# Reordering ScalarE and VectorE work so the background expert lots start earlier in the project and merge steps

A Trainium2 kernel in raw Bass, reviewed for correctness before it was run.

## The reference

~~~python
import jax, jax.numpy as jnp
from jax import lax
import numpy as np
D_MODEL = 1024
BATCH = 1
SEQ = 1024
DEPTH = 1
DEC_BATCH = 1
DEC_SEQ = 32
PAST_LEN = 1024
CHUNK = 64
N_META = 16
HEAD_DIM = 64
FOX_HEADS = 8
SB_HEADS = 8
FOX_WIDTH = FOX_HEADS * HEAD_DIM
SB_WIDTH = SB_HEADS * HEAD_DIM
Q_BLOCK = 128
NORM_EPS = 1e-6
MASK_VALUE = -1e30
PEER_HEADS = 8
PEER_N_KEYS = 128
PEER_N_EXPERTS = PEER_N_KEYS * PEER_N_KEYS
PEER_DK = 256
PEER_HALF = PEER_DK // 2
PEER_TOPK = 16
PEER_BLOCK = 256
IN_SIZES = (FOX_WIDTH, FOX_WIDTH, FOX_WIDTH, FOX_HEADS, SB_WIDTH, SB_WIDTH, SB_WIDTH, D_MODEL, D_MODEL)
IN_WIDTH = sum(IN_SIZES)
SPLIT_POINTS = tuple(int(s) for s in np.cumsum(IN_SIZES)[:-1])
kernel_name = "gated_fox_stickbreak_peer_stream_step"
def rms_norm(x, g):
    xf = x.astype(jnp.float32)
    y = xf * lax.rsqrt(jnp.mean(xf * xf, axis=-1, keepdims=True) + NORM_EPS)
    return (y * g.astype(jnp.float32)).astype(x.dtype)
def sweep_query_blocks(block_fn, q_arrays, q_pos):
    lq = q_pos.shape[0]
    blk = min(Q_BLOCK, lq)
    nb = -(-lq // blk)
    pad = nb * blk - lq
    def to_blocks(a):
        a = jnp.pad(a, [(0, 0), (0, pad)] + [(0, 0)] * (a.ndim - 2))
        a = a.reshape(a.shape[0], nb, blk, *a.shape[2:])
        return jnp.moveaxis(a, 1, 0)
    blocks = tuple(to_blocks(a) for a in q_arrays)
    pos = jnp.pad(q_pos, (0, pad), constant_values=-1).reshape(nb, blk)
    out = lax.map(lambda args: block_fn(args[0], *args[1]), (pos, blocks))
    out = jnp.moveaxis(out, 0, 1)
    return out.reshape(out.shape[0], nb * blk, *out.shape[3:])[:, :lq]
def fox_attention(q, c_q, k, v, c_k, q_pos, k_pos):
    scale = HEAD_DIM ** -0.5
    ck_t = jnp.transpose(c_k, (0, 2, 1))
    def block(qpos, qb, cqb):
        s = jnp.einsum('bqhd,bkhd->bhqk', qb, k).astype(jnp.float32) * scale
        s = s + (jnp.transpose(cqb, (0, 2, 1))[..., None] - ck_t[:, :, None, :])
        valid = k_pos[None, :] <= qpos[:, None]
        p = jax.nn.softmax(jnp.where(valid, s, MASK_VALUE), axis=-1)
        return jnp.einsum('bhqk,bkhd->bqhd', p.astype(v.dtype), v)
    return sweep_query_blocks(block, (q, c_q), q_pos)
def stick_breaking_attention(q, k, v, q_pos, k_pos):
    scale = HEAD_DIM ** -0.5
    def block(qpos, qb):
        z = jnp.einsum('bqhd,bkhd->bhqk', qb, k).astype(jnp.float32) * scale
        valid = k_pos[None, :] < qpos[:, None]
        m = jnp.where(valid, jax.nn.log_sigmoid(-z), 0.0)
        tail = lax.cumsum(m, axis=3, reverse=True) - m
        a = jnp.where(valid, jnp.exp(jax.nn.log_sigmoid(z) + tail), 0.0)
        return jnp.einsum('bhqk,bkhd->bqhd', a.astype(v.dtype), v)
    return sweep_query_blocks(block, (q,), q_pos)
def token_mixers(n, fox_k_past, fox_v_past, fox_logf_past, sb_k_past, sb_v_past,
                 w_in, b_forget, fox_q_norm, fox_k_norm, w_o_fox, w_o_sb, w_out):
    bsz, lq, _ = n.shape
    past = fox_k_past.shape[1]
    proj = n @ w_in
    fq, fk, fv, ff, sq, sk, sv, ga, gb = jnp.split(proj, SPLIT_POINTS, axis=-1)
    heads = lambda t, h: t.reshape(bsz, lq, h, HEAD_DIM)
    fq = rms_norm(heads(fq, FOX_HEADS), fox_q_norm)
    fk = rms_norm(heads(fk, FOX_HEADS), fox_k_norm)
    fv = heads(fv, FOX_HEADS)
    logf = jax.nn.log_sigmoid((ff + b_forget).astype(jnp.float32))
    sq, sk, sv = heads(sq, SB_HEADS), heads(sk, SB_HEADS), heads(sv, SB_HEADS)
    q_pos = past + jnp.arange(lq, dtype=jnp.int32)
    k_pos = jnp.arange(past + lq, dtype=jnp.int32)
    fk_all = jnp.concatenate([fox_k_past.astype(fk.dtype), fk], axis=1)
    fv_all = jnp.concatenate([fox_v_past.astype(fv.dtype), fv], axis=1)
    c = jnp.cumsum(jnp.concatenate([fox_logf_past.astype(jnp.float32), logf], axis=1), axis=1)
    sk_all = jnp.concatenate([sb_k_past.astype(sk.dtype), sk], axis=1)
    sv_all = jnp.concatenate([sb_v_past.astype(sv.dtype), sv], axis=1)
    o_fox = fox_attention(fq, c[:, past:], fk_all, fv_all, c, q_pos, k_pos)
    o_sb = stick_breaking_attention(sq, sk_all, sv_all, q_pos, k_pos)
    y_fox = o_fox.reshape(bsz, lq, FOX_WIDTH) @ w_o_fox
    y_sb = o_sb.reshape(bsz, lq, SB_WIDTH) @ w_o_sb
    merged = jax.nn.sigmoid(ga) * y_fox + jax.nn.sigmoid(gb) * y_sb
    return merged @ w_out, (fk, fv, logf, sk, sv)
def peer_ffn(n, w_peer_q, sub_keys_1, sub_keys_2, expert_u, expert_v):
    shape = n.shape
    x = n.reshape(-1, D_MODEL)
    t = x.shape[0]
    blk = min(PEER_BLOCK, t)
    nb = -(-t // blk)
    xb = jnp.pad(x, ((0, nb * blk - t), (0, 0))).reshape(nb, blk, D_MODEL)
    def block(xt):
        q = (xt @ w_peer_q).reshape(blk, PEER_HEADS, 2, PEER_HALF)
        s1 = jnp.einsum('thc,nc->thn', q[:, :, 0], sub_keys_1).astype(jnp.float32)
        s2 = jnp.einsum('thc,nc->thn', q[:, :, 1], sub_keys_2).astype(jnp.float32)
        v1, i1 = lax.top_k(s1, PEER_TOPK)
        v2, i2 = lax.top_k(s2, PEER_TOPK)
        cand = (v1[..., :, None] + v2[..., None, :]).reshape(blk, PEER_HEADS, PEER_TOPK * PEER_TOPK)
        sc, ci = lax.top_k(cand, PEER_TOPK)
        e1 = jnp.take_along_axis(i1, ci // PEER_TOPK, axis=-1)
        e2 = jnp.take_along_axis(i2, ci % PEER_TOPK, axis=-1)
        eidx = e1 * PEER_N_KEYS + e2
        g = jax.nn.softmax(sc, axis=-1)
        act = jax.nn.gelu(jnp.einsum('thkd,td->thk', expert_u[eidx], xt), approximate=False)
        w = (g * act.astype(jnp.float32)).astype(expert_v.dtype)
        return jnp.einsum('thk,thkd->td', w, expert_v[eidx])
    out = lax.map(block, xb).reshape(nb * blk, D_MODEL)[:t]
    return out.reshape(shape).astype(n.dtype)
def layer_forward(x, fox_k_past, fox_v_past, fox_logf_past, sb_k_past, sb_v_past,
                  norm_mix, w_in, b_forget, fox_q_norm, fox_k_norm, w_o_fox, w_o_sb, w_out,
                  norm_ffn, w_peer_q, sub_keys_1, sub_keys_2, expert_u, expert_v):
    y, rows = token_mixers(rms_norm(x, norm_mix), fox_k_past, fox_v_past, fox_logf_past,
                           sb_k_past, sb_v_past, w_in, b_forget, fox_q_norm, fox_k_norm,
                           w_o_fox, w_o_sb, w_out)
    h = x + y
    out = h + peer_ffn(rms_norm(h, norm_ffn), w_peer_q, sub_keys_1, sub_keys_2, expert_u, expert_v)
    return out, rows
def run_stack(x, past_of_layer, weights):
    rows = []
    for layer in range(DEPTH):
        x, r = layer_forward(x, *past_of_layer(layer), *(p[layer] for p in weights))
        rows.append(r)
    new_rows = tuple(jnp.stack(list(col), axis=0) for col in zip(*rows))
    return x, new_rows
def setup_inputs(seed: int = 0) -> dict:
    key = jax.random.key(seed)
    ks = jax.random.split(key, 24)
    nrm = lambda k, shape, s=1.0: jax.random.normal(k, shape, jnp.float32) * s
    cache_len = N_META + PAST_LEN
    return {
        "x_prompt": nrm(ks[0], (BATCH, SEQ, D_MODEL)),
        "x_sample": nrm(ks[1], (DEC_BATCH, DEC_SEQ, D_MODEL)),
        "cache_fox_k": nrm(ks[2], (DEPTH, DEC_BATCH, cache_len, FOX_HEADS, HEAD_DIM)),
        "cache_fox_v": nrm(ks[3], (DEPTH, DEC_BATCH, cache_len, FOX_HEADS, HEAD_DIM)),
        "cache_fox_logf": jax.nn.log_sigmoid(2.0 + nrm(ks[4], (DEPTH, DEC_BATCH, cache_len, FOX_HEADS), 0.5)),
        "cache_sb_k": nrm(ks[5], (DEPTH, DEC_BATCH, cache_len, SB_HEADS, HEAD_DIM)),
        "cache_sb_v": nrm(ks[6], (DEPTH, DEC_BATCH, cache_len, SB_HEADS, HEAD_DIM)),
        "meta_tokens": nrm(ks[7], (N_META, D_MODEL)),
        "norm_mix": 1.0 + nrm(ks[8], (DEPTH, D_MODEL), 0.02),
        "w_in": nrm(ks[9], (DEPTH, D_MODEL, IN_WIDTH), D_MODEL ** -0.5),
        "b_forget": 2.0 + nrm(ks[10], (DEPTH, FOX_HEADS), 0.1),
        "fox_q_norm": 1.0 + nrm(ks[11], (DEPTH, HEAD_DIM), 0.02),
        "fox_k_norm": 1.0 + nrm(ks[12], (DEPTH, HEAD_DIM), 0.02),
        "w_o_fox": nrm(ks[13], (DEPTH, FOX_WIDTH, D_MODEL), FOX_WIDTH ** -0.5),
        "w_o_sb": nrm(ks[14], (DEPTH, SB_WIDTH, D_MODEL), SB_WIDTH ** -0.5),
        "w_out": nrm(ks[15], (DEPTH, D_MODEL, D_MODEL), D_MODEL ** -0.5),
        "norm_ffn": 1.0 + nrm(ks[16], (DEPTH, D_MODEL), 0.02),
        "w_peer_q": nrm(ks[17], (DEPTH, D_MODEL, PEER_HEADS * PEER_DK), D_MODEL ** -0.5),
        "peer_sub_keys_1": nrm(ks[18], (DEPTH, PEER_N_KEYS, PEER_HALF), PEER_HALF ** -0.5),
        "peer_sub_keys_2": nrm(ks[19], (DEPTH, PEER_N_KEYS, PEER_HALF), PEER_HALF ** -0.5),
        "expert_u": nrm(ks[20], (DEPTH, PEER_N_EXPERTS, D_MODEL), D_MODEL ** -0.5),
        "expert_v": nrm(ks[21], (DEPTH, PEER_N_EXPERTS, D_MODEL), PEER_HEADS ** -0.5),
    }
def reference(x_prompt, x_sample, cache_fox_k, cache_fox_v, cache_fox_logf, cache_sb_k, cache_sb_v,
              meta_tokens, norm_mix, w_in, b_forget, fox_q_norm, fox_k_norm, w_o_fox, w_o_sb, w_out,
              norm_ffn, w_peer_q, peer_sub_keys_1, peer_sub_keys_2, expert_u, expert_v):
    weights = (norm_mix, w_in, b_forget, fox_q_norm, fox_k_norm, w_o_fox, w_o_sb, w_out,
               norm_ffn, w_peer_q, peer_sub_keys_1, peer_sub_keys_2, expert_u, expert_v)
    bsz = x_prompt.shape[0]
    dt = x_prompt.dtype
    meta = jnp.broadcast_to(meta_tokens.astype(dt)[None], (bsz, N_META, D_MODEL))
    x_full = jnp.concatenate([meta, x_prompt], axis=1)
    empty_fox = jnp.zeros((bsz, 0, FOX_HEADS, HEAD_DIM), dt)
    empty_logf = jnp.zeros((bsz, 0, FOX_HEADS), jnp.float32)
    empty_sb = jnp.zeros((bsz, 0, SB_HEADS, HEAD_DIM), dt)
    prompt_past = lambda layer: (empty_fox, empty_fox, empty_logf, empty_sb, empty_sb)
    y_full, (fk_p, fv_p, fl_p, sk_p, sv_p) = run_stack(x_full, prompt_past, weights)
    y_prompt = y_full[:, N_META:]
    sample_past = lambda layer: (cache_fox_k[layer], cache_fox_v[layer], cache_fox_logf[layer],
                                 cache_sb_k[layer], cache_sb_v[layer])
    y_sample, (fk_s, fv_s, fl_s, sk_s, sv_s) = run_stack(x_sample, sample_past, weights)
    return (y_prompt, y_sample, fk_p, fv_p, fl_p, sk_p, sv_p, fk_s, fv_s, fl_s, sk_s, sv_s)
_drawn_inputs = setup_inputs
def setup_inputs(seed=0):
    import zlib
    import numpy as np
    out = dict(_drawn_inputs(seed))
    spreads = {}
    factors = {'cache_fox_logf': 74.27,
     'norm_mix': 2.693,
     'fox_q_norm': 5.33,
     'fox_k_norm': 3.129,
     'norm_ffn': 4.852}
    for name, (base, spread) in spreads.items():
        noise = np.random.default_rng([zlib.crc32(name.encode()), seed]).standard_normal(out[name].shape)
        drawn = base * np.exp(spread * noise) if base else spread * noise
        out[name] = __import__('jax').numpy.asarray(drawn.astype(out[name].dtype))
    for name, factor in factors.items():
        out[name] = (out[name] * factor).astype(out[name].dtype)
    return out
~~~

## The kernel before

This version passed the check below.

Parts that the change does not touch are left out, as marked.

~~~python
from contextlib import ExitStack
import concourse.bass as bass
from concourse import mybir
F32 = mybir.dt.float32
F32R = mybir.dt.float32r
BF16 = mybir.dt.bfloat16
U32 = mybir.dt.uint32
ALU = mybir.AluOpType
ACT = mybir.ActivationFunctionType
AX = mybir.AxisListType
P = 128
D = 1024
KD = D // P
HEADS = 8
DH = 64
WID = HEADS * DH
META = 16
NP = META + 1024
NS = 32
PAST = META + 1024
KS = PAST + NS
T = NP + NS
TILES = -(-T // P)
LAST = T - (TILES - 1) * P
SAMPLES = TILES - 1
EPS = 1e-6
MASK = -1e30
KINDS = 2
BANK = 512
START = 1
NK = 128
TOPK = 16
WIDE = 3
NARROW = 4
CELLS = WIDE * TOPK + (TOPK - WIDE) * NARROW
PAIRS = HEADS // 2
PW = 2 * DH
LOT = 4
NU = 10
ND = 4
LOTS = NK // LOT
WAVES = (((0, 1),), ((2, 3),), ((4, 5),), ((6, 7),), ((8,),))
CHUNKS = 16
NW = 4
CW = 4 * BANK
ARENA = 22640
# ... lines 47 to 72 left out
QK = (0, 1, 3, 4)
COLS = 10
NT = 4
SCRATCH = ("q_fox", "k_fox", None, "q_sb", "k_sb")
NEW = [(0, 1, SAMPLES), (2, 3, 4), (5, 6, 7), (), ()]
ABREAST = 3
SHARE = {"project": 1.4, "attend": 0.8, "outputs": 0.7, "y": 1.3, "merged": 0.7, "h": 1.3, "norm": 0.7, "turned": 0.7,
         "queries": 0.9, "halves": 0.9, "experts": 0.75}
LEFT = 16
ON_VECTOR = {"project": 4, "y": 4, "h": 4, "outputs": 2, "merged": 2, "norm": 2, "turned": 2, "queries": 2, "halves": 0, "experts": 0,
             "samples": 1}
class Projections:
    def __init__(self):
# ... lines 86 to 90 left out
        for g, tiles in enumerate(NEW):
# ... lines 92 to 111 left out
            self.all_normed.append(normed)
            self.all_s.append(list(slots))
            self.all_t.append(list(banks))
    def slot(self, g, c, ti):
        return c % 2 * len(NEW[g]) + ti
    def bank(self, g, c, ti):
        return (c * len(NEW[g]) + ti) % 4
    def behind(self, g, c, ti):
        n = c * len(NEW[g]) + ti - 4
        return self.staged[g, n // len(NEW[g]), n % len(NEW[g])] if n >= 0 else None
def keys_of(t):
    return META + (t + 1) * P if t != SAMPLES else KS
# ... lines 124 to 130 left out
class Plan:
    def __init__(self):
        self.units, self.pairs, self.cks = [], [], []
        self.first, self.end, self.first_pair = [], [], []
        for g, subs in enumerate(WAVES):
            self.first_pair.append(len(self.pairs))
            self.first.append(len(self.units))
            for sub in subs:
                for hp in range(PAIRS):
# ... lines 140 to 145 left out
                    self.pairs.append((g, sub, hp))
            self.end.append(len(self.units))
        kinds = [u[-1] for u in self.units]
        self.kind_no = [kinds[:n].count(kinds[n]) for n in range(len(kinds))]
# ... lines 150 to 172 left out
        self.tiles = [sum(subs, ()) for subs in WAVES]
        self.lots, self.kind_of = {}, {}
        for g in range(1, len(WAVES)):
            steps = [(("project", g, c), "project", SHARE["project"] * len(NEW[g]) / 2) for c in range(COLS if NEW[g] else 0)]
            steps += [(("attend", g, s), "attend", SHARE["attend"]) for s in range(self.end[g] - self.first[g])]
            steps += [(("merge", g, s), name[0], SHARE[name[0]]) for s, name in enumerate(merge_steps(self.tiles[g]))]
            first = self.tiles[g - 1][0] * LOTS
            count = self.tiles[g][0] * LOTS - first - (0 if g < len(WAVES) - 1 else LEFT)
            total, done = sum(w for _, _, w in steps), 0
            for step, kind, w in steps:
                a = first + int(done * count / total + 1e-6)
                done += w
                self.lots[step] = range(a, first + int(done * count / total + 1e-6))
                for b in self.lots[step]:
                    self.kind_of[b] = kind if g < len(WAVES) - 1 else "samples"
        self.rest = range(SAMPLES * LOTS - LEFT, ALL_SLOTS // LOT)
    def on_dve(self, k):
        j = k
        kind = self.kind_of.get(k // LOT)
        if kind in ON_VECTOR:
            return j % LOT < ON_VECTOR[kind]
        return j % LOT == 0 or (j % LOT == 1 and j // LOT % 2 == 1)
def merge_steps(tiles):
    steps = [("outputs",), ("y", 0), ("y", 1), ("merged",), ("h", 0), ("h", 1), ("norm",), ("turned",)]
    picks = [(hp, ti) for hp in range(PAIRS) for ti in range(len(tiles))]
    for h in range(HEADS):
        ready = [x for x in picks[:1] if x[0] < h // 2]
        steps.append(("queries", h, ready[0] if ready else None))
        picks = picks[len(ready):]
    steps += [("halves", x) for x in picks]
    return steps + [("experts", ti, part) for ti in range(len(tiles)) for part in range(EXPERT_PARTS)]
EXPERT_PARTS = 5
ALL_SLOTS = (TILES - 1) * NK + NK // 4
def tile_of(k):
    return min(k // NK, SAMPLES)
def slots_to(t):
    return (t + 1) * NK if t < SAMPLES else ALL_SLOTS
def stream(nc, io, dram, keep, consts):
    plan = Plan()
    proj = Projections()
    cq = keep["cq"]
    ident, ident_b, masks, iota16 = consts["ident"], consts["ident_b"], consts["masks"], consts["iota16"]
    iota16_b = consts["iota16_b"]
    slots = ALL_SLOTS
    dve_slots = [sum(plan.on_dve(i) for i in range(k)) for k in range(slots + 1)]
    pe_slots = [k - n for k, n in enumerate(dve_slots)]
    with ExitStack() as ctx:
        sb = lambda n, s, d=F32: ctx.enter_context(nc.sbuf_tensor(n, s, d))
        sem = lambda n: ctx.enter_context(nc.semaphore(n))
        uv = [sb(f"uv{i}", [P, 2, D]) for i in range(NU)]
        nr = [sb(f"nr{i}", [P, D]) for i in range(3)]
        held = [sb(f"held{i}", [P, D]) for i in range(2)]
        diag = [sb(f"diag{i}", [P, P]) for i in range(ND)]
        rows_u = sb("rows_u", [P, 4, NK], U32)
# ... lines 227 to 314 left out
        pv = ctx.enter_context(nc.psum_tensor("pv", [P, D], F32))
        pb = ctx.enter_context(nc.psum_tensor("pb", [P, 6, BANK], F32))
# ... lines 317 to 388 left out
        def wait_chunk_used(eng, n):
# ... lines 390 to 398 left out
            c -= 2 * COLS
            first, nt = plan.tiles[g][0], len(plan.tiles[g])
            if c >= 8:
                eng.wait_ge(q_ready, wave_heads(g) + c - 7)
            elif c % 2 == 0:
                eng.wait_ge(chunk_used, used + COLS + c // 2 + 1)
            elif c < 4:
                eng.wait_ge(y_ready, 2 * first + (c // 2 + 1) * nt)
            else:
                eng.wait_ge(h_ready, 2 * first + (c // 2 - 1) * nt)
        with nc.Block() as block:
            @block.sync
            def _(sp):
# ... lines 412 to 475 left out
                def store_forget(g):
# ... lines 477 to 483 left out
                    else:
                        sp.dma_start(dram["c_p"][:, 0:META + 2 * P], ct[:, 1:1 + META + 2 * P]).then_inc(c_stored, 16)
                        sp.dma_start(dram["c_s"], cs).then_inc(c_stored, 16)
                def project(g):
                    if not g:
                        sp.dma_start(g_mix[:], io["norm_mix"]).then_inc(small_in, 16)
# ... lines 490 to 525 left out
                for g, tiles in enumerate(plan.tiles):
# ... lines 527 to 531 left out
                    for i, pair in enumerate(plan.pairs):
                        if pair[0] == g:
# ... lines 534 to 536 left out
                            load_ck(2 * i + 1)
                    sp.wait_ge(o_out, plan.end[g])
                    for c in range(NW):
                        load_chunk(g, c)
# ... lines 541 to 601 left out
            def _(pe):
# ... lines 603 to 670 left out
                def attend(g):
                    n0, units = plan.first[g], plan.end[g] - plan.first[g]
                    for s in range(-2, units + 2):
# ... lines 674 to 680 left out
                        if 0 <= s < units:
                            beside(("attend", g, s))
                def merge(g):
                    tiles = plan.tiles[g]
                    nt = len(tiles)
                    width = sum(query_rows(t) for t in tiles)
                    chunk = lambda c: chunk_no(g, 2 * COLS + c)
                    def turn_outputs():
                        pe.wait_ge(o_out, plan.end[g])
                        for ti, t in enumerate(tiles):
                            r = query_rows(t)
# ... lines 692 to 737 left out
                    def turn_normed():
                        for ti, t in enumerate(tiles):
# ... lines 740 to 745 left out
                            mm.then_inc(n_turned, 1)
                    def queries(h):
                        n = chunk(8 + h)
                        if h == 0:
# ... lines 750 to 773 left out
                    for s, step in enumerate(merge_steps(tiles)):
                        if step[0] == "outputs":
                            turn_outputs()
                        elif step[0] == "y":
                            project_outputs(step[1])
                        elif step[0] == "merged":
                            turn_merged()
                        elif step[0] == "h":
                            project_merged(step[1])
                        elif step[0] == "turned":
                            turn_normed()
                        elif step[0] == "queries":
                            h = step[1]
                            queries(h)
                            if h:
                                scores_of(h - 1)
                            if h == HEADS - 1:
                                scores_of(h)
                        beside(("merge", g, s))
                def project(g):
                    tiles = NEW[g]
                    def forget():
# ... lines 796 to 800 left out
                    def column_half(c, half):
# ... lines 802 to 804 left out
                        for ti, t in enumerate(tiles):
                            r = rows_of(t)
                            if half == 0 and proj.behind(g, c, ti):
                                pe.wait_ge(staged, proj.behind(g, c, ti))
                            for f in range(4):
                                mm = nc.tensor.matmul(pb[0:r, proj.bank(g, c, ti), :], x_turned(ti, half * 4 + f, r), w[:, f, :],
# ... lines 811 to 846 left out
                    for c in range(COLS):
# ... lines 848 to 853 left out
                        if c == 4:
                            turn_logs()
                        elif c == 6:
                            turn_sums()
                        beside(("project", g, c))
                for g in range(len(WAVES)):
                    if NEW[g]:
                        project(g)
                    else:
                        pe.wait_ge(s_used, banks_before(g))
# ... lines 864 to 868 left out
                    attend(g)
                    merge(g)
                for b in plan.rest:
                    background(b - 1)
# ... lines 873 to 875 left out
            def _(act):
# ... lines 877 to 925 left out
                    nc.scalar.activation(o[k][ti][0:r, h * DH:(h + 1) * DH], po[0:r], ACT.Copy,
                                         scale=1.0 if k else stat[0:r, i % 2, 2:3]).then_inc(o_out, 1)
                def diagonals(b):
                    act.wait_ge(weighted, b + 1)
                    for k in range(b * LOT, (b + 1) * LOT):
                        if plan.on_dve(k):
                            continue
                        n = pe_slots[k]
                        if n >= ND:
                            act.wait_ge(valued, n - ND + 1)
                        nc.scalar.activation(diag[n % ND][:], ident[:], ACT.Copy,
                                             scale=wgt[b % 2][:, k % LOT:k % LOT + 1]).then_inc(diag_made, 1)
                def gelus(b):
                    act.wait_ge(dotted, (b + 1) * LOT)
                    if b >= 2:
                        act.wait_ge(weighted, b - 1)
                    nc.scalar.activation(gel[b % 2][:], dots[b % 2][:], ACT.Gelu).then_inc(gelu, 1)
                def ahead(step):
                    for b in list(plan.lots.get(step, ()))[:1]:
                        if b:
                            diagonals(b - 1)
                def behind(step):
                    for i, b in enumerate(plan.lots.get(step, ())):
                        if i:
                            diagonals(b - 1)
                        gelus(b)
                def attend(g):
                    n0, units = plan.first[g], plan.end[g] - plan.first[g]
                    nc.scalar.preload_act_table_set("natural_log_exp_and_others")
                    for s in range(-2, units + 2):
                        inside = 0 <= s < units
                        if 0 <= s + 1 < units:
                            magnitudes(n0 + s + 1)
                        if inside:
                            ahead(("attend", g, s))
                        if 0 < s <= units:
                            turn_out(n0 + s - 1)
                        if inside:
                            probabilities(n0 + s)
                        if s >= 2:
                            take_output(n0 + s - 2)
                        if inside:
                            behind(("attend", g, s))
                            if plan.lots.get(("attend", g, s), ()):
                                nc.scalar.preload_act_table_set("natural_log_exp_and_others")
                def merge(g):
                    tiles = plan.tiles[g]
# ... lines 973 to 989 left out
                            row = nr[t % 3][0:r]
                            nc.scalar.activation(row, xh[ti][0:r], ACT.Square, accum_out=st[0:r, 0:1]).then_inc(h_sq, 1)
                            act.wait_ge(h_ms, t + 1)
                            nc.scalar.activation(st[0:r, 2:3], st[0:r, 1:2], ACT.Sqrt).then_inc(h_rt, 1)
                            act.wait_ge(h_rs, t + 1)
                            nc.scalar.activation(row, xh[ti][0:r], ACT.Copy, scale=st[0:r, 3:4]).then_inc(h_normed, 1)
                    def take_normed():
                        for ti, t in enumerate(tiles):
                            r = query_rows(t)
                            act.wait_ge(n_turned, t + 1)
                            nc.scalar.activation(n2t[:, :, ti * P:ti * P + r], pturn[:, :, 0:r], ACT.Copy).then_inc(n2_out, 1)
                    def take_queries(h):
                        act.wait_ge(q_ready, wave_heads(g) + h + 1)
                        if h >= 2 and h % 2 == 0:
                            act.wait_ge(s_made, g * PAIRS + h // 2)
                        if h >= 2 and h % 2:
                            act.wait_ge(s_ready, banks_before(g) + h // 2 * len(tiles))
                        nc.scalar.activation(qh[h % 2][:, :, 0:width], pb[:, 4 + h % 2, :].rearrange("p (a q) -> p a q", a=2)[:, :, 0:width],
                                             ACT.Copy).then_inc(q_out, 1)
                    for s, step in enumerate(merge_steps(tiles)):
                        ahead(("merge", g, s))
                        if step[0] == "outputs":
                            take_outputs()
                        elif step[0] == "merged":
                            take_merged()
                        elif step[0] == "norm":
                            norm()
                        elif step[0] == "turned":
                            take_normed()
                        elif step[0] == "queries":
                            take_queries(step[1])
                        elif step[0] == "experts" and step[2] == EXPERT_PARTS - 2:
                            t = tiles[step[1]]
                            r = query_rows(t)
                            act.wait_ge(shifted, t + 1)
                            nc.scalar.activation(ex[0:r], ex[0:r], ACT.Exp).then_inc(expd, 1)
                        behind(("merge", g, s))
                def project(g):
                    tiles = NEW[g]
                    def turn_out_column(c, ti):
                        n, r = proj.turned[g, c, ti], rows_of(tiles[ti])
                        act.wait_ge(col_turned, n + 1)
                        if n >= NT:
                            act.wait_ge(t_stored[n % NT], proj.t_stored[n - NT])
                        nc.scalar.activation(tst[n % NT].rearrange("p (g t) -> p g t", g=4)[:, :, 0:r],
                                             pt.rearrange("p (g t) -> p g t", g=4)[:, :, 0:r], ACT.Copy,
                                             scale=DH ** -0.5 if c in (0, 3) else 1.0).then_inc(col_turned_out, 1)
                    def store_column(c):
                        for ti, t in enumerate(tiles):
                            r, sem = rows_of(t), s_stored[proj.slot(g, c, ti)]
                            row = stage[proj.slot(g, c, ti)]
                            if c == 1:
                                act.wait_ge(normed, proj.normed[g, c, ti])
                                store_rows(act, (io["fk_p"], io["fk_s"]), row, t, sem)
                            elif c in (2, 4, 5):
                                act.wait_ge(staged, proj.staged[g, c, ti])
                                store_rows(act, {2: (io["fv_p"], io["fv_s"]), 4: (io["sk_p"], io["sk_s"]), 5: (io["sv_p"], io["sv_s"])}[c],
                                           row, t, sem)
                            elif c >= 6:
                                act.wait_ge(staged, proj.staged[g, c, ti])
                                act.dma_start(dram["gates"][first_row(t):first_row(t) + r, (c - 6) * BANK:(c - 5) * BANK], row[0:r]).then_inc(sem, 16)
# ... lines 1051 to 1057 left out
                    def take_column(c, ti):
# ... lines 1059 to 1065 left out
                        nc.scalar.activation(stage[slot][0:r], pb[0:r, proj.bank(g, c, ti), :], ACT.Sigmoid if c >= 6 else ACT.Copy,
                                             scale=rstd[0:r, ti:ti + 1]).then_inc(staged, 1)
                    def roots(c):
                        for ti, t in enumerate(tiles):
                            r = rows_of(t)
                            act.wait_ge(hms, proj.normed[g, c, ti])
                            nc.scalar.activation(hs[0:r, ti, 1, :], hs[0:r, ti, 0, :], ACT.Sqrt).then_inc(hrt, 1)
                    def logs():
                        act.wait_ge(ff_mag, tiles_to(g + 1))
                        for ti, t in enumerate(tiles):
                            r = rows_of(t)
                            step(nc.scalar.activation(ffa[0:r, ti], ffa[0:r, ti], ACT.Exp, scale=-1.0))
                            nc.scalar.activation(ffa[0:r, ti], ffa[0:r, ti], ACT.Ln, bias=1.0).then_inc(ff_log, 1)
                    def take_logs():
                        act.wait_ge(lt_ready, g + 1)
                        if g:
                            n = len(tiles) * P
                            nc.scalar.activation(lt[:, 1:1 + n], pf[0:HEADS, 0:n], ACT.Copy).then_inc(lt_out, 1)
                        else:
                            nc.scalar.activation(lt[:, 1 + META:1 + META + 2 * P], pf[0:HEADS, 0:2 * P], ACT.Copy).then_inc(lt_out, 1)
                            nc.scalar.activation(ls[:, PAST:KS], pf[0:HEADS, 2 * P:2 * P + NS], ACT.Copy).then_inc(lt_out, 1)
                            nc.scalar.activation(lt[:, 1:1 + META], pf[0:HEADS, 2 * P + NS:2 * P + LAST], ACT.Copy).then_inc(lt_out, 1)
                    if g:
                        act.wait_ge(named, plan.tiles[g][0])
                    for ti, t in enumerate(tiles):
                        r = rows_of(t)
                        act.wait_ge(xr_in[ti], 16 * (g + 1))
                        nc.scalar.activation(xr[ti][0:r], xr[ti][0:r], ACT.Square, accum_out=ss[0:r, ti:ti + 1]).then_inc(rows_sq, 1)
                    for ti, t in enumerate(tiles):
                        r = rows_of(t)
                        act.wait_ge(ms_ready, tiles_to(g) + ti + 1)
                        nc.scalar.activation(rstd[0:r, ti:ti + 1], ss[0:r, ti:ti + 1], ACT.Sqrt).then_inc(rt_ready, 1)
                    act.wait_ge(rstd_ready, tiles_to(g + 1))
                    for c in range(COLS):
                        ahead(("project", g, c))
                        if c - 1 in QK:
                            turn_out_column(c - 1, 0)
                        for ti in range(len(tiles)):
                            take_column(c, ti)
                        if c - 1 in QK:
                            for ti in range(1, len(tiles)):
                                turn_out_column(c - 1, ti)
                        if c - 1 in QK:
                            store_turned(c - 1)
                        if c == 2:
                            store_column(1)
                        if c >= 2:
                            store_column(c)
                        if c < 2:
                            roots(c)
                        elif c == 2:
                            logs()
                        elif c == 4:
                            take_logs()
                        behind(("project", g, c))
                for g in range(len(WAVES)):
                    if NEW[g]:
                        project(g)
                    attend(g)
                    merge(g)
                for b in plan.rest:
                    diagonals(b - 1)
                    gelus(b)
                diagonals(plan.rest[-1])
            @block.vector
            def _(dve):
                step = Chain(dve, dve_step)
                count = [0]
                def mark(ins):
                    ins.then_inc(picked, 1)
                    count[0] += 1
                    return count[0]
                def invert(n):
                    g, pair, cki, hp, hh, t, ti, tj, k = plan.units[n]
                    if k:
                        return
# ... lines 1142 to 1173 left out
                def weigh(b):
# ... lines 1175 to 1184 left out
                    for k in range(b * LOT, (b + 1) * LOT):
                        if not plan.on_dve(k):
                            continue
                        n, v = dve_slots[k], uv[k % NU][:, 1, :]
                        if n:
# ... lines 1190 to 1194 left out
                def close(t):
# ... lines 1196 to 1202 left out
                    ins.then_inc(ended, 1)
                def lots(step):
                    for b in plan.lots.get(step, ()):
                        dot(b)
                        weigh(b)
                def attend(g):
                    n0, units = plan.first[g], plan.end[g] - plan.first[g]
                    for s in range(-2, units + 2):
                        inside = 0 <= s < units
# ... lines 1212 to 1215 left out
                        if inside:
                            lots(("attend", g, s))
                def top16(values, scores, left, index):
                    rows = range(len(values))
                    first = [mark(nc.vector.max(values[i][:, 0:8], scores[i])) for i in rows]
                    taken = []
                    for i in rows:
                        dve.wait_ge(picked, first[i])
                        mark(nc.vector.max_index(index[i][:, 0:8], values[i][:, 0:8], scores[i]))
                        taken.append(mark(nc.vector.match_replace(left[i], values[i][:, 0:8], scores[i], -3.0e38)))
# ... lines 1226 to 1244 left out
                def pick_experts(t, ti, part):
# ... lines 1246 to 1248 left out
                    if part == 0:
# ... lines 1250 to 1252 left out
                        for i0, i1, at, width in ((0, WIDE, 0, TOPK), (WIDE, TOPK, WIDE * TOPK, NARROW)):
                            part_grid = [r, HEADS, i1 - i0, width]
                            cells = cand[0:r, :, at:at + (i1 - i0) * width].rearrange("p h (a b) -> p h a b", b=width)
                            mark(nc.vector.tensor_tensor(cells, top[ti][0:r, 0, :, i0:i1].unsqueeze(3).to_broadcast(part_grid),
                                                         top[ti][0:r, 1, :, 0:width].unsqueeze(2).to_broadcast(part_grid), ALU.add))
                    elif part in (1, 2):
                        heads = range(4 * part - 4, 4 * part)
                        top16([sc[0:r, h] for h in heads], [cand[0:r, h] for h in heads],
                              [rest2[0:r, h] for h in heads], [ci[0:r, h] for h in heads])
                    elif part == 3:
                        nc.vector.tensor_tensor(ex[0:r], sc[0:r], sc[0:r, :, 0:1].to_broadcast([r, HEADS, TOPK]), ALU.subtract).then_inc(shifted, 1)
                        last = mark(nc.vector.tensor_copy(cell[0:r], ci[0:r]))
                        dve.wait_ge(picked, last)
                        last = mark(nc.vector.tensor_scalar(late[0:r], cell[0:r], float(WIDE * TOPK), None, ALU.is_ge))
                        dve.wait_ge(picked, last)
                        mark(nc.vector.scalar_tensor_tensor(out=turned_by[0:r, 0], in0=late[0:r], scalar=float(WIDE * (NARROW - TOPK)),
# ... lines 1269 to 1308 left out
                def merge(g):
# ... lines 1310 to 1328 left out
                            dve.wait_ge(x_in[ti], 16 * (g + 1))
                            dve.wait_ge(h_ready, 2 * tiles[0] + c * len(tiles) + ti + 1)
                            nc.vector.tensor_tensor(xh[ti][0:r, cols], xh[ti][0:r, cols], pb[0:r, ti * 2 + c, :], ALU.add).then_inc(h_added, 1)
                    def norm():
                        dve.wait_ge(g_in, 16 * (g + 1))
                        for ti, t in enumerate(tiles):
                            r = query_rows(t)
                            dve.wait_ge(h_sq, t + 1)
                            nc.vector.tensor_scalar(st[0:r, 1:2], st[0:r, 0:1], 1.0 / D, EPS, ALU.mult, ALU.add).then_inc(h_ms, 1)
                            dve.wait_ge(h_rt, t + 1)
                            nc.vector.reciprocal(st[0:r, 3:4], st[0:r, 2:3]).then_inc(h_rs, 1)
                            dve.wait_ge(h_normed, t + 1)
                            nc.vector.tensor_tensor(nr[t % 3][0:r], nr[t % 3][0:r], g_row[0:r], ALU.mult).then_inc(nr_ready, 1)
                    for s, name in enumerate(merge_steps(tiles)):
                        if name[0] == "y":
                            merge_rows(name[1])
                        elif name[0] == "h":
                            add_rows(name[1])
                        elif name[0] == "norm":
                            norm()
                        elif name[0] == "queries" and name[2]:
                            pick_halves(g, *name[2])
                        elif name[0] == "halves":
                            pick_halves(g, *name[1])
                        elif name[0] == "experts":
                            pick_experts(tiles[name[1]], name[1], name[2])
                        lots(("merge", g, s))
                step(nc.vector.memset(ones[:], 1.0))
                nc.vector.tensor_reduce(sel[:], ident[:].rearrange("p (s t) -> p t s", s=4), AX.X, ALU.add).then_inc(sel_made, 1)
                def project(g):
                    tiles = NEW[g]
                    def head_norms(c):
                        for ti, t in enumerate(tiles):
                            r = rows_of(t)
                            row = stage[proj.slot(g, c, ti)][0:r]
                            dve.wait_ge(staged, proj.staged[g, c, ti])
                            step(nc.vector.tensor_tensor(sq[0:r], row, row, ALU.mult))
                            step(nc.vector.tensor_reduce(hs[0:r, ti, 0, :], sq[0:r].rearrange("p (h d) -> p h d", h=HEADS), AX.X, ALU.add))
                            nc.vector.tensor_scalar(hs[0:r, ti, 0, :], hs[0:r, ti, 0, :], 1.0 / DH, EPS, ALU.mult, ALU.add).then_inc(hms, 1)
                        for ti, t in enumerate(tiles):
                            r = rows_of(t)
                            by_head = stage[proj.slot(g, c, ti)][0:r].rearrange("p (h d) -> p h d", h=HEADS)
                            dve.wait_ge(hrt, proj.normed[g, c, ti])
                            step(nc.vector.reciprocal(hs[0:r, ti, 2, :], hs[0:r, ti, 1, :]))
# ... lines 1373 to 1375 left out
                    def forget():
                        dve.wait_ge(ff_ready, g + 1)
                        for ti, t in enumerate(tiles):
                            r = rows_of(t)
                            step(nc.vector.scalar_tensor_tensor(out=ffz[0:r, ti, :], in0=pf[0:r, ti * HEADS:(ti + 1) * HEADS],
                                                                scalar=rstd[0:r, ti:ti + 1], in1=bf[0:r, :], op0=ALU.mult, op1=ALU.add))
                            step(nc.vector.tensor_scalar(ffa[0:r, ti], ffz[0:r, ti], -1.0, None, ALU.mult))
                            nc.vector.tensor_tensor(ffa[0:r, ti], ffa[0:r, ti], ffz[0:r, ti], ALU.max).then_inc(ff_mag, 1)
                    def logs():
                        dve.wait_ge(ff_log, tiles_to(g + 1))
                        for ti, t in enumerate(tiles):
                            r = rows_of(t)
                            step(nc.vector.tensor_scalar(ffz[0:r, ti], ffz[0:r, ti], 0.0, None, ALU.min))
                            ins = nc.vector.tensor_tensor(logf[0:r, ti], ffz[0:r, ti], ffa[0:r, ti], ALU.subtract)
                            if ti < len(tiles) - 1:
# ... lines 1391 to 1393 left out
                    def running_sums():
# ... lines 1395 to 1398 left out
                        nc.vector.tensor_tensor_scan(ct[:, 0:1 + n], one.to_broadcast([HEADS, 1 + n]), lt[:, 0:1 + n], 0.0,
                                                     ALU.mult, ALU.add).then_inc(c_ready, 1)
                        if not g:
                            nc.vector.tensor_tensor_scan(cs, one.to_broadcast([HEADS, KS]), ls, 0.0, ALU.mult, ALU.add).then_inc(c_ready, 1)
                        dve.wait_ge(c_ready, g + 2)
                        step(nc.vector.tensor_copy(carry[:], ct[:, n:n + 1]))
                    def take_sums():
                        dve.wait_ge(cq_ready, g + 1)
                        for ti, t in enumerate(tiles):
                            r = query_rows(t)
                            nc.vector.tensor_copy(cq[0:r, t, :], pf[0:r, ti * HEADS:(ti + 1) * HEADS]).then_inc(cq_out, 1)
                    if not g:
                        dve.wait_ge(small_in, 96)
                    dve.wait_ge(xt_in, 16 * tiles_to(g + 1))
                    for k in range(KD):
                        nc.vector.tensor_scalar(xt[:, k, :], xt[:, k, :], g_mix[:, k:k + 1], None, ALU.mult).then_inc(xg_ready, 1)
                    third = xt_third[:, :, 0:rows_of(tiles[2])]
                    nc.vector.tensor_tensor(third, third, g_mix[:].unsqueeze(2).to_broadcast([P, KD, rows_of(tiles[2])]),
# ... lines 1417 to 1426 left out
                    for c in range(COLS):
                        if c < 2:
                            head_norms(c)
                        if c == 1:
                            forget()
                        elif c == 3:
                            logs()
                        elif c == 5:
                            running_sums()
                        elif c == 7:
                            take_sums()
                        lots(("project", g, c))
                step(nc.vector.memset(carry[:], 0.0))
                for g in range(len(WAVES)):
                    if NEW[g]:
                        project(g)
                    attend(g)
                    merge(g)
                for b in plan.rest:
                    dot(b)
                    weigh(b)
                close(TILES - 1)
def constants(nc, consts):
    with ExitStack() as ctx:
        made = ctx.enter_context(nc.semaphore("made"))
# ... lines 1452 to 1467 left out
def build(nc, io):
# ... lines 1469 to 1472 left out
    dram = {n: nc.dram_tensor(f"scratch_{n}", list(s), F32, kind="Internal").ap() for n, s in dram.items()}
    consts, keep = {}, {}
    with ExitStack() as ctx:
        def sb(group, n, s, d=F32):
            group[n] = ctx.enter_context(nc.sbuf_tensor(n, s, d))
# ... lines 1478 to 1485 left out
OUTPUTS = [
# ... lines 1487 to 1494 left out
def kernel(**inputs):
# ... lines 1496 to 1521 left out
    io = {n: nc.dram_tensor(n, list(v.shape), mybir.dt.from_np(v.dtype), kind="ExternalInput").ap() for n, v in arrays.items()}
    for n, shape, _ in OUTPUTS:
        io[n] = nc.dram_tensor(f"out_{n}", list(shape), F32, kind="ExternalOutput").ap()
# ... lines 1525 to 1528 left out
~~~

## The change

The expert work of earlier tiles runs in lots beside the projection, attention and merge of the current wave. This version places a lot's Gelu earlier in ScalarE's order: before the column evacuations in `project`, and before the step's own work in the "outputs" and "queries" merge steps. VectorE likewise runs its lot before `pick_halves` in the query steps. Roots and logs move ahead of the column stores, with an activation table preload added before the logs, so that VectorE and TensorE get their results sooner.

~~~diff
--- before.py
+++ after.py
@@ -201,8 +201,9 @@
         picks = picks[len(ready):]
     steps += [("halves", x) for x in picks]
     return steps + [("experts", ti, part) for ti in range(len(tiles)) for part in range(EXPERT_PARTS)]
 EXPERT_PARTS = 5
+GELU_FIRST = ("outputs", "queries")
 ALL_SLOTS = (TILES - 1) * NK + NK // 4
 def tile_of(k):
     return min(k // NK, SAMPLES)
 def slots_to(t):
@@ -943,10 +944,10 @@
                 def ahead(step):
                     for b in list(plan.lots.get(step, ()))[:1]:
                         if b:
                             diagonals(b - 1)
-                def behind(step):
-                    for i, b in enumerate(plan.lots.get(step, ())):
+                def behind(step, first=0, end=None):
+                    for i, b in list(enumerate(plan.lots.get(step, ())))[first:end]:
                         if i:
                             diagonals(b - 1)
                         gelus(b)
                 def attend(g):
@@ -1007,8 +1008,10 @@
                         nc.scalar.activation(qh[h % 2][:, :, 0:width], pb[:, 4 + h % 2, :].rearrange("p (a q) -> p a q", a=2)[:, :, 0:width],
                                              ACT.Copy).then_inc(q_out, 1)
                     for s, step in enumerate(merge_steps(tiles)):
                         ahead(("merge", g, s))
+                        if step[0] in GELU_FIRST:
+                            behind(("merge", g, s))
                         if step[0] == "outputs":
                             take_outputs()
                         elif step[0] == "merged":
                             take_merged()
@@ -1022,9 +1025,10 @@
                             t = tiles[step[1]]
                             r = query_rows(t)
                             act.wait_ge(shifted, t + 1)
                             nc.scalar.activation(ex[0:r], ex[0:r], ACT.Exp).then_inc(expd, 1)
-                        behind(("merge", g, s))
+                        if step[0] not in GELU_FIRST:
+                            behind(("merge", g, s))
                 def project(g):
                     tiles = NEW[g]
                     def turn_out_column(c, ti):
                         n, r = proj.turned[g, c, ti], rows_of(tiles[ti])
@@ -1099,26 +1103,28 @@
                     for c in range(COLS):
                         ahead(("project", g, c))
                         if c - 1 in QK:
                             turn_out_column(c - 1, 0)
+                        behind(("project", g, c), 0, 1)
                         for ti in range(len(tiles)):
                             take_column(c, ti)
                         if c - 1 in QK:
                             for ti in range(1, len(tiles)):
                                 turn_out_column(c - 1, ti)
+                        if c < 2:
+                            roots(c)
+                        elif c == 2:
+                            nc.scalar.preload_act_table_set("natural_log_exp_and_others")
+                            logs()
+                        elif c == 4:
+                            take_logs()
+                        behind(("project", g, c), 1)
                         if c - 1 in QK:
                             store_turned(c - 1)
                         if c == 2:
                             store_column(1)
                         if c >= 2:
                             store_column(c)
-                        if c < 2:
-                            roots(c)
-                        elif c == 2:
-                            logs()
-                        elif c == 4:
-                            take_logs()
-                        behind(("project", g, c))
                 for g in range(len(WAVES)):
                     if NEW[g]:
                         project(g)
                     attend(g)
@@ -1346,9 +1352,11 @@
                             add_rows(name[1])
                         elif name[0] == "norm":
                             norm()
                         elif name[0] == "queries" and name[2]:
+                            lots(("merge", g, s))
                             pick_halves(g, *name[2])
+                            continue
                         elif name[0] == "halves":
                             pick_halves(g, *name[1])
                         elif name[0] == "experts":
                             pick_experts(tiles[name[1]], name[1], name[2])
~~~

## The check

The check is the build for the chip, then a run in the instruction-level simulator with its race detector on. The run must end, and the outputs must be finite and agree with the reference within bounds. The ways it can end:

A. it passes
B. a data race: two accesses to the same memory (SBUF, PSUM or DRAM) that nothing orders, a PSUM bank conflict among them
C. a semaphore race: a wait that different increments can meet, or an increment or clear that is not ordered with a wait and can change what the wait sees
D. deadlock or hang: instructions wait on each other for ever, whether the build finds the cycle, the simulator stops, or the run times out
E. NaN or inf turns up in an output or on the way
F. wrong values: finite, but they differ from the reference by more than the check allows
G. a read of memory that was never written or still holds another tile's data, or an access out of bounds
H. the build refuses the kernel: no space, an operand or instruction that the hardware rules do not allow, or a check of the builder such as low-precision accumulation
I. the chip stops the program with an error

## The review, before the run

**Least trusted place: `behind(("project", g, c), 0, 1)` before `take_column` on ScalarE.**

`behind` with bounds 0 and 1 calls `gelus(b)` for the first lot of the step. That begins with `act.wait_ge(dotted, (b + 1) * LOT)`. The visible producer of dots is `dot(b)`, which VectorE calls from `lots(step)`.

VectorE's project loop is unchanged. For `c < 2` it runs `head_norms(c)` first and `lots(("project", g, c))` last. `head_norms(c)` opens with `dve.wait_ge(staged, proj.staged[g, c, ti])`. `staged` is raised by ScalarE's `take_column(c, ti)`, which now stands after the Gelu. `head_norms` also waits on `hrt`, raised by `roots(c)`, which comes later still.

Does such a lot exist?
- g=0 has no lots, because `plan.lots` starts at `range(1, len(WAVES))`.
- For g=1, a project step weighs 1.4·3/2 = 2.1, so ten weigh 21.
- Attend is about 32 units (4 pairs × 2 heads × 2 tiles × 2 kinds) at 0.8, or 25.6. The unit list is partly hidden.
- Merge is 0.7+2.6+0.7+2.6+0.7+0.7+7.2+1.8+7.5 = 24.5.
- The total is about 71.1, and `count` is 2·32 − 0 = 64.
- Step c=0 ends at int(2.1·64/71.1) = int(1.89) = 1, so it holds `range(0, 1)`, which is lot 0.
- Step c=1 ends at int(3.78) = 3, so it holds lots 1 and 2.
- For c=0 to be empty the total must exceed 134.4, which needs over 110 attend units. The hidden lines cannot plausibly change this.

Trace of g=1, c=0:
1. ScalarE: `ahead` skips b=0, and `c - 1` is not in `QK`. It then waits for `dotted >= 4`. No earlier step has any lot, so the count is 0.
2. VectorE: `head_norms(0)` waits for the `staged` count of column 0 of wave 1.
3. ScalarE would raise that count only after step 1.

Both engines run their streams in order; the Trainium skill's PSUM page calls the ScalarE and VectorE queues strict FIFO. Neither wait can be met, so this is a closed cycle. The old order called `behind` after `take_column` and `roots`, which broke it.

**Second doubtful place: "queries" in merge.** ScalarE now does its Gelus before `take_queries(h)`. In steps with a pick, VectorE matches by running `lots` before `pick_halves`, and `continue` prevents a second call. With one lot per step this looks consistent. Late waves average over one lot per step. A second lot's gathers may then need uv slots (`NU = 10`) that TensorE frees only in `beside`, after `scores_of(7)` at h=7, which needs `take_queries(7)`. This is never reached here.

**Checked and found safe**
- "outputs": VectorE has no work of its own there, so the dot is not behind ScalarE's `take_outputs`.
- c ≥ 2 in `project`: VectorE's `logs` (c=3) and `running_sums` (c=5) rest on ScalarE's `logs` (c=2) and `take_logs` (c=4), both from earlier trips.
- Column stores (`store_column`) moved later: each keeps its wait on `normed` or `staged`. `stage` alternates by `c % 2`, so the store still precedes the reuse of the slot two columns later.
- `store_turned(c - 1)` after roots or logs: those waits rest on column results, not on that store. The increment order per `t_stored` and `s_stored` semaphore is unchanged.
- `diagonals` and `gelus` keep their mutual order: the `[first:end]` slice keeps the original index, so `if i` still means the same thing.
- `preload_act_table_set` before `logs()` changes only the active table. No shape, dtype, allocation or arithmetic changes.
- Wave 0 executes with no lots, so nothing fails before wave 1.

Chances: A 4%, B 1%, C 1%, D 92%, E 0.5%, F 0.5%, G 0.5%, H 0.5%, I 0%.

Forecast: D

## The result

The version deadlocked.

~~~text
DeadlockException: Deadlock detected!
simulate(): machine quiescent with 57 timeline(s) still parked — deadlock:
  core 0 I-14171: parked on SemWait { wait: SyncWait { sync_type: semaphore, id: 203, ant_name: Some("dotted"), wait_mode: sem_ge_imm, wait_value: Some(4), wait_reg: None }, receive_overhead_ns: 8 }
  core 0 I-14173: parked on DeviceAcquire { device: Engine { engine: Activation, component: WAIT_STAGE }, role: OTHER, parts: DeviceParts { mask: 65535, mode: 0 } }
  core 0 I-14175: parked on DeviceAcquire { device: Engine { engine: Activation, component: WAIT_STAGE }, role: OTHER, parts: DeviceParts { mask: 65535, mode: 0 } }
  core 0 I-14177: parked on DeviceAcquire { device: Engine { engine: Activation, component: WAIT_STAGE }, role: OTHER, parts: DeviceParts { mask: 65535, mode: 0 } }
  core 0 I-14179: parked on DeviceAcquire { device: Engine { engine: Activation, component: WAIT_STAGE }, role: OTHER, parts: DeviceParts { mask: 65535, mode: 0 } }
  core 0 I-14181: parked on DeviceAcquire { device: Engine { engine: Activation, component: WAIT_STAGE }, role: OTHER, parts: DeviceParts { mask: 65535, mode: 0 } }
  core 0 I-14183: parked on DeviceAcquire { device: Engine { engine: Activation, component: WAIT_STAGE }, role: OTHER, parts: DeviceParts { mask: 65535, mode: 0 } }
  core 0 I-14186: parked on DeviceAcquire { device: Engine { engine: Activation, component: WAIT_STAGE }, role: OTHER, parts: DeviceParts { mask: 65535, mode: 0 } }
  core 0 I-19999: parked on SemWait { wait: SyncWait { sync_type: semaphore, id: 112, ant_name: Some("staged"), wait_mode: sem_ge_imm, wait_value: Some(31), wait_reg: None }, receive_overhead_ns: 7 }
  core 0 I-20001: parked on DeviceAcquire { device: Engine { engine: DVE, component: WAIT_STAGE }, role: OTHER, parts: DeviceParts { mask: 65535, mode: 0 } }
  core 0 I-20003: parked on DeviceAcquire { device: Engine { engine: DVE, component: WAIT_STAGE }, role: OTHER, parts: DeviceParts { mask: 65535, mode: 0 } }
  core 0 I-20005: parked on DeviceAcquire { device: Engine { engine: DVE, component: WAIT_STAGE }, role: OTHER, parts: DeviceParts { mask: 65535, mode: 0 } }
  core 0 I-20007: parked on DeviceAcquire { device: Engine { engine: DVE, component: WAIT_STAGE }, role: OTHER, parts: DeviceParts { mask: 65535, mode: 0 } }
  core 0 I-20009: parked on DeviceAcquire { device: Engine { engine: DVE, component: WAIT_STAGE }, role: OTHER, parts: DeviceParts { mask: 65535, mode: 0 } }
  core 0 I-20011: parked on DeviceAcquire { device: Engine { engine: DVE, component: WAIT_STAGE }, role: OTHER, parts: DeviceParts { mask: 65535, mode: 0 } }
[cut]
~~~

## The repair

A later version passed the same check. Against the failing version:

~~~diff
--- before.py
+++ after.py
@@ -1003,37 +1003,36 @@
                         act.wait_ge(q_ready, wave_heads(g) + h + 1)
                         if h >= 2 and h % 2 == 0:
                             act.wait_ge(s_made, g * PAIRS + h // 2)
                         if h >= 2 and h % 2:
                             act.wait_ge(s_ready, banks_before(g) + h // 2 * len(tiles))
                         nc.scalar.activation(qh[h % 2][:, :, 0:width], pb[:, 4 + h % 2, :].rearrange("p (a q) -> p a q", a=2)[:, :, 0:width],
                                              ACT.Copy).then_inc(q_out, 1)
                     for s, step in enumerate(merge_steps(tiles)):
                         ahead(("merge", g, s))
-                        if step[0] in GELU_FIRST:
-                            behind(("merge", g, s))
+                        early = 1 if step[0] in GELU_FIRST else 0
+                        behind(("merge", g, s), 0, early)
                         if step[0] == "outputs":
                             take_outputs()
                         elif step[0] == "merged":
                             take_merged()
                         elif step[0] == "norm":
                             norm()
                         elif step[0] == "turned":
                             take_normed()
                         elif step[0] == "queries":
                             take_queries(step[1])
                         elif step[0] == "experts" and step[2] == EXPERT_PARTS - 2:
                             t = tiles[step[1]]
                             r = query_rows(t)
                             act.wait_ge(shifted, t + 1)
                             nc.scalar.activation(ex[0:r], ex[0:r], ACT.Exp).then_inc(expd, 1)
-                        if step[0] not in GELU_FIRST:
-                            behind(("merge", g, s))
+                        behind(("merge", g, s), early)
                 def project(g):
                     tiles = NEW[g]
                     def turn_out_column(c, ti):
                         n, r = proj.turned[g, c, ti], rows_of(tiles[ti])
                         act.wait_ge(col_turned, n + 1)
                         if n >= NT:
                             act.wait_ge(t_stored[n % NT], proj.t_stored[n - NT])
                         nc.scalar.activation(tst[n % NT].rearrange("p (g t) -> p g t", g=4)[:, :, 0:r],
                                              pt.rearrange("p (g t) -> p g t", g=4)[:, :, 0:r], ACT.Copy,
@@ -1098,32 +1097,33 @@
                     for ti, t in enumerate(tiles):
                         r = rows_of(t)
                         act.wait_ge(ms_ready, tiles_to(g) + ti + 1)
                         nc.scalar.activation(rstd[0:r, ti:ti + 1], ss[0:r, ti:ti + 1], ACT.Sqrt).then_inc(rt_ready, 1)
                     act.wait_ge(rstd_ready, tiles_to(g + 1))
                     for c in range(COLS):
                         ahead(("project", g, c))
                         if c - 1 in QK:
                             turn_out_column(c - 1, 0)
-                        behind(("project", g, c), 0, 1)
+                        early = 1 if c >= 2 else 0
+                        behind(("project", g, c), 0, early)
                         for ti in range(len(tiles)):
                             take_column(c, ti)
                         if c - 1 in QK:
                             for ti in range(1, len(tiles)):
                                 turn_out_column(c - 1, ti)
                         if c < 2:
                             roots(c)
                         elif c == 2:
                             nc.scalar.preload_act_table_set("natural_log_exp_and_others")
                             logs()
                         elif c == 4:
                             take_logs()
-                        behind(("project", g, c), 1)
+                        behind(("project", g, c), early)
                         if c - 1 in QK:
                             store_turned(c - 1)
                         if c == 2:
                             store_column(1)
                         if c >= 2:
                             store_column(c)
                 for g in range(len(WAVES)):
                     if NEW[g]:
                         project(g)
~~~

## Which parts matter

Each of these was run through the same check:

- only the part of the repair at lines 1012 to 1013 (from `if step[0] in GELU_FIRST:`) of the failing version: deadlocked, as before
- only the part of the repair at lines 1107 to 1107 (from `behind(("project", g, c), 0, 1)`) of the failing version: deadlocked, as before
- the repair without its part at lines 1029 to 1030 (from `if step[0] not in GELU_FIRST:`) of the failing version: deadlocked, as before
- the repair without its part at lines 1120 to 1120 (from `behind(("project", g, c), 1)`) of the failing version: deadlocked, as before

## Why

**The fault.** In ScalarE's `project`, the added line `behind(("project", g, c), 0, 1)` stands before the loop that calls `take_column(c, ti)`. For columns 0 and 1 VectorE's order is the opposite: `head_norms(c)` first, `lots(("project", g, c))` last. Each engine now waits for something the other issues later.

**The numbers in the message.** `gelus(b)` opens with `act.wait_ge(dotted, (b + 1) * LOT)`. With `LOT = 4`, the value 4 means lot 0. The `staged` value counts column evacuations, one per tile: wave 0 has `COLS = 10` and three tiles in `NEW[0]`, so it raises `staged` 30 times. The value 31 is therefore tile 0 of column 0 in wave 1, so both engines stand at g=1, c=0.

**Code order on the two engines at g=1, c=0:**
- ScalarE: `ahead` does nothing for b=0, and `c - 1` is not in `QK`. Next comes the wait for `dotted` at 4. Only after it comes `take_column(0, 0)`, whose activation would raise `staged` to 31.
- VectorE: `head_norms(0)` comes first, with `dve.wait_ge(staged, proj.staged[g, c, ti])`, that is 31. Only after it comes `lots`, which calls `dot(0)`. The body of `dot` is left out; it is the evident source of `dotted`.

So ScalarE waits for a dot that lies behind VectorE's wait, and VectorE waits for a column that lies behind ScalarE's wait. The other instructions in the printed part of the message are queued on the same two engines' wait stages. In the earlier version `behind` followed `take_column` and `roots`, so the cycle did not exist. Column 1 has the same shape, but this run never reached it.

**What removes it.** In the repair, `early = 1 if c >= 2 else 0` with `behind(("project", g, c), 0, early)` keeps the Gelu ahead of the evacuation only where VectorE runs no `head_norms`. For c below 2, `behind(("project", g, c), early)` then issues all the lots after the column and its roots.

The two project parts belong together. With only the first, the later call still starts at index 1, so lot 0's Gelu would never be issued. That run deadlocked, and so did the repair without the second part. This is a cure: the Gelu moves to a point where VectorE can already have made the dots.

**The merge parts.** `early = 1 if step[0] in GELU_FIRST else 0` and `behind(("merge", g, s), early)` move all but the first lot of a `GELU_FIRST` step behind the step's own work. The first of the two parts (lines 1012 to 1013) alone still deadlocked. It could not help the printed stop, because wave 0 has no lots and wave 1's projection precedes its merge.

Leaving out only the second merge line also deadlocked. By reading, such a step then loses the Gelus of its second and later lots, which implies that at least one of these steps holds more than one lot.

**What stays open.** The project pair without the merge pair was not run. So nothing shown settles whether the failing version's order in merge would also hang, for instance through the ten `uv` slots. The messages of the partial runs are not printed.

**Not involved.** The repair leaves these as they were, and the repaired version passed with them:
- VectorE's `lots` before `pick_halves`, with its `continue`;
- the later column stores;
- the earlier `roots` and `logs`;
- the added table preload.

## On a chip

Yes, it would hang a chip as well: both waits are real semaphore waits in the code. The Trainium skill's page "PSUM — Partial Sum Buffer" calls the ScalarE and VectorE queues strict FIFO, so neither engine can pass its blocked wait. The skill's page "Debugging Trainium Hangs" lists unsatisfiable waits among the causes of kernel hangs; no chip run is shown.

## The review in hindsight

The review was right in letter, place and trip. The deciding step was setting VectorE's unchanged order, `head_norms(c)` first and `lots(("project", g, c))` last, against ScalarE's new order, and then asking whether a lot exists at that step. Its share arithmetic put lot 0 in `range(0, 1)` at g=1, c=0. The tool's `dotted` at 4 and `staged` at 31 confirm exactly that trip.

The attend-unit count rested on partly hidden lines. The review closed that gap with a bound: the step would be empty only if the total passed 134.4.

It worked the "queries" steps out only for one lot, while noting that late waves average over one. It left the second lot open as a matter of `uv` slots. The repair changed that place too, but no run shows whether it would have hung, so this is not a demonstrated flaw.

## What to carry to other kernels

When a wait is moved earlier on one engine, list what that engine used to signal before it, and check whether the producer of the awaited value waits for any of those signals first, directly or through another engine. Do this for each trip of the loop: here column 0 closed a cycle and column 1 has the same shape by reading, while the repaired version passed with the early order kept from column 2 on. When a list of work is split into an early and a late call, both bounds must change together; changing only the first of the two project calls still deadlocked.
